# A change to a kernel

A Trainium2 kernel in raw Bass. Each change is traced through the code before it is run; then its result is given, and at the end why.

## The inputs

From the reference program:

~~~python
D_MODEL = 1024
BATCH = 1
SEQ = 512
DEPTH = 2
DEC_BATCH = 8
DEC_SEQ = 8
PAST_LEN = 2048
PAGE_SIZE = 128
D_MIX = D_MODEL
HEAD_DIM = 64
D_ATTN = D_MIX // 2
N_HEADS_A = D_ATTN // HEAD_DIM
ROPE_THETA = 500000.0
IDX_HEADS = 8
IDX_DIM = 64
TOPK_MAX = 256
Q_BLOCK = 128
D_POOL = D_MIX // 4
POOL_WINDOWS = (2, 4, 8, 16)
N_POOL_GROUPS = len(POOL_WINDOWS)
POOL_GROUP_DIM = D_POOL // N_POOL_GROUPS
POOL_STATE = max(POOL_WINDOWS) - 1
D_SGU = D_MIX - D_ATTN - D_POOL
SGU_HEADS = 4
SGU_HEAD_DIM = D_SGU // SGU_HEADS
CHUNK = 128
EPS = 1e-6
NEG_INF = -1e30
IN_SPLIT = (D_ATTN, D_ATTN, D_ATTN, IDX_HEADS * IDX_DIM, IDX_DIM, IDX_HEADS, D_ATTN,
            D_POOL, D_POOL, D_SGU, D_SGU, D_SGU)
IN_OFFSETS = tuple(int(o) for o in np.cumsum(IN_SPLIT)[:-1])
D_IN = int(sum(IN_SPLIT))
kernel_name = 'hybrid_dsa_pool_sgu_decode_step'
_drawn_inputs = setup_inputs
def setup_inputs(seed: int = 0) -> dict:
    key = jax.random.key(seed)
    ks = jax.random.split(key, 16)
    f32 = jnp.float32
    n_pages = PAST_LEN // PAGE_SIZE
    n_used = DEC_BATCH * n_pages
    n_pool = (n_used * 5) // 4
    page_table = jax.random.permutation(ks[0], n_pool)[:n_used].reshape(DEC_BATCH, n_pages).astype(jnp.int32)
    nrm = lambda k, s: jax.random.normal(k, s, f32)
    x_prompt = nrm(ks[1], (BATCH, SEQ, D_MODEL))
    x_sample = nrm(ks[2], (DEC_BATCH, DEC_SEQ, D_MODEL))
    cache_k = nrm(ks[3], (DEPTH, n_pool, PAGE_SIZE, N_HEADS_A, HEAD_DIM))
    cache_v = nrm(ks[4], (DEPTH, n_pool, PAGE_SIZE, N_HEADS_A, HEAD_DIM))
    cache_kidx = nrm(ks[5], (DEPTH, n_pool, PAGE_SIZE, IDX_DIM))
    state_pool = nrm(ks[6], (DEPTH, DEC_BATCH, POOL_STATE, D_POOL))
    norm_pre = 1.0 + 0.05 * nrm(ks[7], (DEPTH, D_MODEL))
    w_in = nrm(ks[8], (DEPTH, D_MODEL, D_IN)) * D_MODEL ** -0.5
    pool_w = nrm(ks[9], (DEPTH, N_POOL_GROUPS, POOL_GROUP_DIM, POOL_GROUP_DIM)) * POOL_GROUP_DIM ** -0.5
    pool_scale = 1.0 + 0.1 * nrm(ks[10], (DEPTH, D_POOL))
    sgu_w = nrm(ks[11], (DEPTH, SGU_HEADS, CHUNK, CHUNK)) * CHUNK ** -0.5
    sgu_b = 1.0 + 0.05 * nrm(ks[12], (DEPTH, SGU_HEADS, CHUNK))
    sgu_norm = 1.0 + 0.05 * nrm(ks[13], (DEPTH, D_SGU))
    w_out = nrm(ks[14], (DEPTH, D_MIX, D_MODEL)) * D_MIX ** -0.5
    norm_post = 1.0 + 0.05 * nrm(ks[15], (DEPTH, D_MODEL))
    return {'x_prompt': x_prompt, 'x_sample': x_sample, 'cache_k': cache_k, 'cache_v': cache_v,
            'cache_kidx': cache_kidx, 'state_pool': state_pool, 'page_table': page_table,
            'norm_pre': norm_pre, 'w_in': w_in, 'pool_w': pool_w, 'pool_scale': pool_scale,
            'sgu_w': sgu_w, 'sgu_b': sgu_b, 'sgu_norm': sgu_norm, 'w_out': w_out, 'norm_post': norm_post}
def setup_inputs(seed=0):
    import zlib
    import numpy as np
    out = dict(_drawn_inputs(seed))
    spreads = {}
    factors = {}
    for name, (base, spread) in spreads.items():
        noise = np.random.default_rng([zlib.crc32(name.encode()), seed]).standard_normal(out[name].shape)
        drawn = base * np.exp(spread * noise) if base else spread * noise
        out[name] = __import__('jax').numpy.asarray(drawn.astype(out[name].dtype))
    for name, factor in factors.items():
        out[name] = (out[name] * factor).astype(out[name].dtype)
    return out
~~~

## The kernel

This version passes the check below. Parts that the changes do not touch are left out, as marked.

~~~python
from contextlib import ExitStack
import numpy as np
import concourse.bass as bass
from concourse import mybir
F32 = mybir.dt.float32
I32 = mybir.dt.int32
BF16 = mybir.dt.bfloat16
ALU = mybir.AluOpType
ACT = mybir.ActivationFunctionType
AX_X = mybir.AxisListType.X
D = 1024
DEPTH = 2
SEQ = 512
NB, TQ = 8, 8
PAST = 2048
PAGE = 128
NPG = PAST // PAGE
H, HD = 8, 64
# ... lines 19 to 25 left out
P = 128
NS = NB * TQ
NROW = SEQ + NS
PT_TILES = SEQ // P
ST = PT_TILES
RTO = (ST, 0, 1, 2, 3)
RTP = (0, 1, 2, 3, ST)
# ... lines 33 to 35 left out
PAIRS = NB // 2
NCH = NPG // 4
# ... lines 38 to 48 left out
def _pack():
    parts = []
# ... lines 51 to 61 left out
    for rt in range(PT_TILES):
# ... lines 63 to 70 left out
    for w in WINDOWS:
        inside = (s <= t) & (s > t - w)
        band.append(inside / w - (s == t))
        first = inside / np.minimum(w, t + 1) - (s == t)
        band0.append(first[:, :16])
        prev.append((((s - P) > t - w) / w)[:, :16])
        sb, sj = np.divmod(np.arange(NB * NSTATE), NSTATE)
        tb, tt = np.divmod(np.arange(NS), TQ)
        st_.append((sb[:, None] == tb[None]) & (sj[:, None] - NSTATE > tt[None] - w))
        st_[-1] = st_[-1] / w
        same = tb[:, None] == tb[None]
        new.append((same & (tt[:, None] <= tt[None]) & (tt[:, None] > tt[None] - w)) / w - np.eye(NS))
# ... lines 83 to 92 left out
    sp, sh, sr, sq = pr // 32, (pr // 16) % 2, (pr // TQ) % 2, pr % TQ
    own_new = (sh == 1)[:, None] & (b_[None] == (2 * sp + sr)[:, None]) & (t_[None] <= sq[:, None])
# ... lines 95 to 97 left out
    add("ownhead", ((pr[:, None] // TQ) % (H // 2) == np.arange(H // 2)[None]) * 1.0)
    own_row = (pr[:, None] // NS == np.arange(16)[None] // TQ) & (pr[:, None] % TQ == np.arange(16)[None] % TQ)
    half = (pr // (NS // 2)) % 2
    add("target", np.concatenate([own_row & (half == e)[:, None] for e in range(2)], 1) * 1.0)
    add("spread", (np.arange(P)[:, None] == t_[None]) * 1.0)
    add("block", (b_[:, None] == b_[None]) * 1.0)
    return np.concatenate(parts, 1)
CONSTS = _pack()
_ROW = np.arange(P)
SELECTORS = np.concatenate([(((_ROW // 16) % 2 == t)[:, None] & (((_ROW // TQ) % 2)[:, None] == (_ROW // NS)[None])
                             & ((_ROW % TQ)[:, None] == (_ROW % TQ)[None])) for t in range(2)], 1).astype(np.float32)
_BIT = (1 << np.arange(BITS - 1, -1, -1)).astype(np.int32)
_FLIP = np.concatenate([_BIT[:-1] ^ _BIT[1:], _BIT[-1:]])
BIT_TABLE = np.tile(np.concatenate([_BIT, _FLIP])[None], (P, 1))
HPAIRS = [(i, c) for i in range(PT_TILES) for c in range(NC4)]
# ... lines 113 to 119 stand in the diff
    tiles += [("z", l, "qi", rt) for rt in range(PT_TILES)]
    for name in ("q", "k", "v"):
        tiles += [("z", l, name, rt) for rt in RTO]
    for name in ("uv", "ga", "xg"):
        tiles += [("z", l, name, rt) for rt in RTP]
# ... lines 125 to 239 stand in the diff
    no, count = {}, {}
    for s in STEPS:
        no[s] = count.get(s[0], 0)
        count[s[0]] = no[s] + 1
    return no, count
NO, COUNT = _ordinals()
PAGES = [s for s in STEPS if s[0] == "K" or s[0] == "V" and s[3] < NCH]
PAGE_NO = {s: n for n, s in enumerate(PAGES)}
TILES_OF = {}
for _s in STEPS:
    if _s[0] == "z":
        TILES_OF.setdefault((_s[1], CHUNK[_s[2]][0]), []).append(_s)
    elif _s[0] == "out":
        TILES_OF.setdefault((_s[1], len(CHUNKS) + _s[3]), []).append(_s)
CHUNK_OF = {t: n for n, ts in TILES_OF.items() for t in ts}
def _act_uses(s):
    kind, l = s[:2]
    if kind in ("z", "T", "kip", "K", "snew", "turn", "out"):
# ... lines 258 to 261 left out
def _dve_uses(s):
    kind = s[0]
    if kind in ("qis", "kis", "whx", "sgus", "H", "mk", "yo", "pl", "sg", "py", "gT", "gaS", "yT"):
        return [s]
    if kind in ("xT", "L"):
# ... lines 267 to 269 left out
ACT_NO = {u: n for n, u in enumerate(ACT_USES)}
ACT_FULL = {u: sum(v[0] != "K" for v in ACT_USES[:n + 1]) for n, u in enumerate(ACT_USES)}
def _dve_banks():
    bank, before, last, n = {}, {}, {2: None, 3: None, 6: None}, 0
    scoring, scored, last6 = True, {}, {}
    order = [2, 3, 6]
    layer = 0
    for s in STEPS:
        if s[0] == "S" and s[2:] == (0, 0):
            scoring, layer = True, s[1]
            last6[layer] = last[6]
        for u in _dve_uses(s):
            b = next(b for b in order if b != 6 or not scoring)
            order.remove(b)
            order.append(b)
            bank[u], before[u], last[b], scored[u] = b, last[b], n, layer
            n += 1
        if s[0] == "H" and s[2] == 2:
# ... lines 288 to 290 left out
DVE_NO = {u: n for n, u in enumerate(DVE_USES)}
DVE_BANK, DVE_BEFORE, DVE_SCORED, BANK6_LAST = _dve_banks()
HEAD_TURNS = [s for s in STEPS if s[0] == "P"]
KI_NO = {s[1::2]: n for n, s in enumerate(s for s in STEPS if s[0] == "rope" and s[2] == "ki")}
# ... lines 295 to 302 left out
def build(nc, x_prompt, x_sample, k_pages_t, v_pages_n, kidx_t, state_pool, page_order, norm_pre_t, w_in, pool_w,
# ... lines 304 to 307 left out
    with ExitStack() as ctx:
# ... lines 309 to 312 left out
        bank = [ctx.enter_context(nc.psum_tensor(f"bank{i}", [P, 512], F32)) for i in range(8)]
# ... lines 314 to 328 left out
        V = vt[:, :].rearrange("p (t d) -> p t d", t=5)
# ... lines 330 to 343 left out
        ZB = zb[:, :].rearrange("p (t d) -> p t d", t=5)
# ... lines 345 to 348 left out
        SHC = [sh[:, i * PAST:(i + 1) * PAST] for i in range(2)]
        SHN = [sh[:, 2 * PAST + i * NS:2 * PAST + (i + 1) * NS] for i in range(2)]
# ... lines 351 to 357 left out
        KX = [gr[:, 0:PAST], gr[:, PAST:2 * PAST], sh[:, 0:PAST], sh[:, PAST:2 * PAST]]
        GA = gr[:, 0:2560].rearrange("p (t d) -> p t d", t=5)
# ... lines 360 to 364 left out
        KINT = small[:, 512:576]
# ... lines 366 to 368 left out
        def const(name, parts=P):
# ... lines 370 to 387 left out
        wt = sb("wt", 4 * P)
# ... lines 389 to 421 left out
        ki_in, odd_in = sem("indexer_keys_in"), sem("odd_indexer_keys_in")
        act_keys_in = sem("scalar_indexer_keys_in")
# ... lines 424 to 439 left out
        out_full, od_ready = sem("sample_out_full"), sem("own_heads_ready")
# ... lines 441 to 464 left out
        def load_keys(eng, kind, l, pair, par, arrived, parts=range(NCH)):
            for j in parts:
                nos = nc.values_load_multi_w_load_instructions(
                    table[0:1, pair * 32 + j * 8:pair * 32 + j * 8 + 8], engines=(kind,), min_val=0, max_val=n_pool - 1,
                    skip_runtime_bounds_check_because="page_table names pages of the pool")[1]
                for u in range(2):
                    for e in range(2):
                        c0 = j * 512 + (u * 2 + e) * PAGE
                        eng.dma_start(KX[pair][par * HD:(par + 1) * HD, c0:c0 + PAGE],
                                      kidx_t[l, bass.ds(nos[u * 4 + par * 2 + e], 1), :, :].rearrange("o d n -> (o d) n"))\
                            .then_inc(arrived, 16)
        def keys_free(eng, l, pair):
            if l == 0:
                return
            if pair < 2:
                eng.wait_ge(dve_free, max(dve_emptied("gT", l - 1, 3), dve_emptied("yT", l - 1, ST), dve_emptied("gaS", l - 1)))
            else:
                eng.wait_ge(act_full, act_filled("turn", l - 1, 3, NCH))
                eng.wait_ge(dve_full, dve_filled("yo", l - 1, 3))
        @block.sync
        def _(sp):
            sp.dma_start(table[0:1, :], page_order).then_inc(table_in, 16)
            for rt in RTO:
                sp.dma_start(X[rt][0:rows(rt), :], x_rows(x_prompt, x_sample, rt)).then_inc(x_in[rt], 16)
            sp.wait_ge(table_in, 16)
            def page_nos(q, n):
                return nc.values_load_multi_w_load_instructions(
                    table[0:1, bass.ds(q, n)], engines=(mybir.EngineType.SP,), min_val=0, max_val=n_pool - 1,
                    skip_runtime_bounds_check_because="page_table names pages of the pool")[1]
            def load_groups(cache, l, nos, used):
                for gi in range(4):
                    if used is not None:
                        sp.wait_ge(group_used, used + gi)
                    for e in range(2):
                        sp.dma_start(PG[2 * gi + e], cache[l, bass.ds(nos[2 * gi + e], 1), :, :].rearrange("o p n -> p (o n)"))\
                            .then_inc(group_in[gi], 16)
# ... lines 501 to 507 stand in the diff
                    if first == 0:
                        load_groups(cache, l, page_nos(pair * 32, 8), None)
                    with sp.Fori(1 if first == 0 else 0, NCH) as m:
                        load_groups(cache, l, page_nos(m * 8 + pair * 32, 8), m * 4 + (4 * first - 3))
        @block.gpsimd
        def _(pool):
            n_id = CONST["ident"][1]
            def load_w(l, i):
                n = l * NW + i
                if n >= 2:
                    lw, iw = divmod(n - 2, NW)
                    pool.wait_ge(act_full, act_filled(*TILES_OF[lw, iw][-1]))
# ... lines 520 to 528 left out
            def load_small(l):
# ... lines 530 to 534 left out
                pool.dma_start(stt_[0:NB * NSTATE, :], state_pool[l].rearrange("b s d -> (b s) d")).then_inc(small_in, 16)
# ... lines 536 to 546 left out
            for pair in (2, 3):
                load_keys(pool, mybir.EngineType.Pool, 0, pair, 1, odd_in)
            pool.wait_ge(pw_zeroed, 1)
            load_small(0)
            for s in STEPS:
# ... lines 552 to 556 left out
                if kind == "rope" and s[2] == "ki":
# ... lines 558 to 561 left out
                elif kind == "rope" and s[2] == "k":
# ... lines 563 to 567 left out
                elif kind == "z" and s[2] == "v":
# ... lines 569 to 572 left out
                    pool.dma_start(dst, V[0:rows(rt), rt, :]).then_inc(st_v, 16)
# ... lines 574 to 584 left out
                elif kind == "xl":
                    rt = s[2]
                    if rt in (0, 1):
                        pool.wait_ge(dve_free, dve_emptied("L", l, 2, NC4 - 1, 1))
                        pool.wait_ge(rs_free, done("pi", l, 3, NC4 - 1))
                    else:
                        pool.wait_ge(smax_ready, done("mx", l, PAIRS - 1))
# ... lines 592 to 598 left out
                elif kind == "gpost":
                    pool.wait_ge(dve_full, dve_filled("pl", l, 2))
# ... lines 601 to 603 left out
                elif kind == "ldsmall" and l + 1 < DEPTH:
                    pool.wait_ge(dve_free, max(dve_emptied("py", l, ST), dve_emptied("sg", l, ST)))
# ... lines 606 to 623 left out
        def _(act):
# ... lines 625 to 627 left out
            def copy_z(l, name, rt):
                m = rows(rt)
                if name == "kg":
                    if rt == (ST if l == 0 else 0) and l > 0:
                        act.wait_ge(st_cv, 16 * l)
                        act.wait_ge(x_new, done("res", l - 1, RES[-1]))
# ... lines 634 to 642 left out
                elif name == "v":
                    if rt == RTO[0] and l > 0:
                        act.wait_ge(st_v, 16 * 5 * l)
                        act.wait_ge(pv_done, l * NHP)
                        act.wait_ge(out_full, l * PAIRS)
# ... lines 648 to 650 left out
                elif name == "xg":
                    if rt == RTP[0]:
                        act.wait_ge(rs_free, done("pi", l, 3, NC4 - 1))
# ... lines 654 to 677 left out
            def copy_turned(l, name, rt):
                b = full("T", l, name, rt)
                if name == "q" and rt == ST:
                    for t in range(2):
                        for k in range(2):
                            part = slice(t * HD, (t + 1) * HD)
# ... lines 684 to 693 left out
            def norm(l, rt):
# ... lines 695 to 697 left out
                else:
                    act.wait_ge(x_new, done("res", l - 1, rt))
                    act.wait_ge(dve_full, dve_filled("pl", l - 1, 3))
                    act.wait_ge(st_xb, 16 * 9 * l)
                nc.scalar.activation(JUNK[0:m, :], X[rt][0:m, :], ACT.Square, accum_out=SS[0:m, rt:rt + 1]).then_inc(sq_done, 1)
                act.wait_ge(var_ready, done("norm", l, rt))
                nc.scalar.activation(RSTD[0:m, rt:rt + 1], VAR[0:m, rt:rt + 1], ACT.Sqrt).then_inc(rstd_in, 1)
            def copy_turned_weights(l, p, j):
                n = NO["turn", l, p, j]
                b = full("turn", l, p, j)
                if j >= 2:
                    act.wait_ge(group_used, page_used("V", l, p, j - 2))
                elif j == 1 and n >= 2:
                    act.wait_ge(out_full, NO["V", l, p, 0] // (NCH + 1))
                elif j == 0 and n >= 2:
                    lp, pp = (l, p - 1) if p > 0 else (l - 1, PAIRS - 1)
                    act.wait_ge(group_used, page_used("V", lp, pp, NCH - 1))
# ... lines 715 to 735 left out
            for s in STEPS:
# ... lines 737 to 739 left out
                elif kind == "keys":
                    pair, j = s[2:]
# ... lines 742 to 753 left out
                elif kind == "S":
                    j, p = s[2:]
                    w = 512 if j < 2 else NS
                    if j == 0 and p == 0 and l > 0:
                        act.wait_ge(out_full, l * PAIRS)
                    if j > 0 and p == 0:
                        act.wait_ge(dve_full, dve_filled("H", l, j - 1))
# ... lines 761 to 764 left out
                elif kind == "silu":
                    if s[2] == "ga":
                        act.wait_ge(act_free, max(act_emptied("z", l, "ga", rt) for rt in RTP))
                        nc.scalar.activation(GA[:, 0:PT_TILES, :], GA[:, 0:PT_TILES, :], ACT.Silu)
                        nc.scalar.activation(GA[0:NS, ST, :], GA[0:NS, ST, :], ACT.Silu).then_inc(silu_done, 1)
                    else:
                        act.wait_ge(act_free, max(act_emptied("z", l, "kg", rt) for rt in RTP))
# ... lines 772 to 783 left out
                elif kind == "K":
                    p, j = s[2:]
                    if j == NCH - 1 and p >= 2:
                        act.wait_ge(dve_full, dve_filled("yo", l, p - 2))
# ... lines 788 to 793 left out
                elif kind == "exp":
                    i = s[2] % 2
                    act.wait_ge(smax_ready, done("mx", *s[1:]))
# ... lines 797 to 808 left out
                elif kind == "E":
                    i, c = s[2:]
                    w = (i + 1) * P
                    act.wait_ge(nb_ready, done("L", l, i, c))
# ... lines 813 to 834 left out
        def _(dve):
            steps = [0]
            def then(ins):
                steps[0] += 1
                ins.then_inc(step, 1)
                dve.wait_ge(step, steps[0])
# ... lines 841 to 846 left out
            def rope(view, m, heads, rt, n):
# ... lines 848 to 859 left out
            def rope_step(l, name, rt):
                m = rows(rt)
                n = NO["rope", l, name, rt]
                dve.wait_ge(act_free, act_emptied("z", l, "kg" if name == "ki" else name, rt))
                if name == "ki":
                    ki = ZB[0:m, rt, 0:HD]
                    rope(ki, m, 1, rt, n).then_inc(roped, 1)
                    dve.wait_ge(roped, n + 1)
                    nc.vector.tensor_copy(ZB[0:m, rt, 128:192], ki)
                    nc.vector.tensor_copy(ZB[0:m, rt, 192:256], ki).then_inc(ki_doubled, 1)
                    return
                z = {"qi": ZA, "q": ZA, "k": ZB}[name]
                rope(z[0:m, rt, :], m, H, rt, n).then_inc(roped, 1)
                if name == "qi" and rt == ST:
# ... lines 874 to 876 left out
                    if l > 0:
                        dve.wait_ge(st_v, 16 * 5 * l)
                        dve.wait_ge(out_full, l * PAIRS)
# ... lines 880 to 882 left out
            def search(l, a, b):
# ... lines 884 to 888 left out
                if a == 0:
                    dve.wait_ge(dve_free, dve_emptied("H", l, 2))
# ... lines 891 to 899 left out
            def take(l):
# ... lines 901 to 920 left out
            def mask_piece(l, p, j):
                dve.wait_ge(act_free, act_emptied("K", l, p, j) if j < NCH else act_emptied("snew", l, p))
                b = full("mk", l, p, j)
                part = SHC[p % 2][:, j * 512:(j + 1) * 512] if j < NCH else SHN[p % 2]
# ... lines 925 to 927 left out
            def sample_max(l, p):
                i = p % 2
                dve.wait_ge(dve_free, dve_emptied("mk", l, p, NCH))
                then(nc.vector.tensor_reduce(MX5[i][:, 0:1], MX5[i], AX_X, ALU.max))
                nc.vector.tensor_scalar(MXN[:, i:i + 1], MX5[i][:, 0:1], -HD ** -0.5, None, ALU.mult).then_inc(smax_ready, 1)
            def own_heads(l, p):
                i = p % 2
                dve.wait_ge(exp_done, done("exp", l, p))
# ... lines 936 to 938 left out
                dve.wait_ge(out_full, l * PAIRS + p + 1)
                acc = acc_bank[:, i * DP:(i + 1) * DP].rearrange("p (h d) -> p h d", h=H // 2)
                nc.vector.scalar_tensor_tensor(OD[i].rearrange("p (h d) -> p h d", h=H // 2), acc, e,
                                               OWN.unsqueeze(2).to_broadcast([P, H // 2, HD]), ALU.mult, ALU.mult)\
                    .then_inc(od_ready, 1)
            def norm(l, rt):
                m = rows(rt)
                dve.wait_ge(sq_done, done("norm", l, rt))
                nc.vector.tensor_scalar(VAR[0:m, rt:rt + 1], SS[0:m, rt:rt + 1], 1.0 / D, EPS, ALU.mult, ALU.add)\
                    .then_inc(var_ready, 1)
                dve.wait_ge(rstd_in, done("norm", l, rt))
# ... lines 950 to 963 left out
            def prompt_logits(l, i, c):
# ... lines 965 to 974 left out
                dve.wait_ge(dve_free, dve_emptied("L", l, i, c, 1))
                nc.vector.tensor_scalar(NB_[:, n:n + 2], MXP[:, n:n + 2], -HD ** -0.5, None, ALU.mult).then_inc(nb_ready, 1)
            def scale_gates(l, i):
                dve.wait_ge(p_ready, done("E", l, i, NC4 - 1))
                dve.wait_ge(silu_done, done("silu", l, "ga"))
                then(nc.vector.reciprocal(SM[:, i * H:(i + 1) * H], SM[:, i * H:(i + 1) * H]))
                ga = GA[:, i, :].rearrange("p (h d) -> p h d", h=H)
                nc.vector.tensor_tensor(ga, ga, SM[:, i * H:(i + 1) * H].unsqueeze(2).to_broadcast([P, H, HD]), ALU.mult)\
                    .then_inc(gs_ready, 1)
            def row_stats(l, rt):
                m = rows(rt)
                dve.wait_ge(act_free, act_emptied("z", l, "uv", rt))
# ... lines 987 to 1001 left out
            def gate(l, rt):
# ... lines 1003 to 1009 left out
                dve.wait_ge(dve_free, dve_emptied("sg", l, rt))
                dve.wait_ge(silu_done, done("silu", l, "ys"))
                nc.vector.tensor_tensor(YS[0:m, rt, :], YS[0:m, rt, :], ZB[0:m, rt, 0:DP], ALU.mult).then_inc(y_ready, 1)
            def scale_pool(l, rt):
                m = rows(rt)
                dve.wait_ge(act_free, act_emptied("z", l, "xg", rt))
# ... lines 1016 to 1018 left out
            def residual(l, rt):
# ... lines 1020 to 1025 left out
                dve.wait_ge(ostd_in, done("res", l, rt))
# ... lines 1027 to 1036 left out
            for s in STEPS:
# ... lines 1038 to 1055 left out
                elif kind == "whx":
                    b = full(*s)
                    for t in range(2):
                        part = slice(t * HD, (t + 1) * HD)
# ... lines 1060 to 1064 left out
                elif kind == "qis":
                    b = full(*s)
                    for t in range(2):
                        part = slice(t * HD, (t + 1) * HD)
# ... lines 1069 to 1140 left out
                elif kind == "gT":
# ... lines 1142 to 1145 left out
                    dve.wait_ge(pv_done, done("PV", l, i, NC4 - 1))
# ... lines 1147 to 1154 left out
                elif kind == "pl":
# ... lines 1156 to 1158 left out
                    if rt != RTP[0]:
                        dve.wait_ge(dve_full, dve_filled("py", l, RTP[RTP.index(rt) - 1]))
# ... lines 1161 to 1170 left out
                elif kind == "gaS":
                    b = full(*s)
                    dve.wait_ge(dve_free, dve_emptied("yo", l, PAIRS - 1))
# ... lines 1174 to 1177 left out
        def _(pe):
# ... lines 1179 to 1200 left out
            def project_tile(l, name, rt):
# ... lines 1202 to 1207 left out
                pe.wait_ge(dve_free, dve_emptied("xT", l, rt, 1))
# ... lines 1209 to 1215 left out
            def k_step(l, p, j):
                s = PAGE_NO["K", l, p, j]
                bk = act_bank("K", l, p, j)
                for u in range(2):
                    two = []
                    for par in range(2):
                        gi = 2 * u + par
                        pe.wait_ge(group_in[gi], 32 * (s + 1))
                        two.append(pg[:, 2 * gi * DA:(2 * gi + 2) * DA].rearrange("p (e c n) -> p e c n", e=2, c=NC4))
                    for k in range(2):
                        for par in range(2):
                            for e in range(2):
                                r0 = par * NS + e * 32
                                mm = pe.matmul(bk[r0:r0 + 32, u * 256:(u + 1) * 256], QBX[:, 2 * e + k, 2 * p + par, :],
                                               two[par][:, :, 2 * e + k, :], start=(k == 0), stop=(k == 1),
                                               tile_position=(0, r0), skip_group_check=True)
                            if k == 1:
                                mm.then_inc(group_used, 1)
            def new_keys(l, p):
                bk = act_bank("snew", l, p)
                pe.wait_ge(act_free, act_emptied("T", l, "k", ST))
                for k in range(2):
                    for par in range(2):
                        for e in range(2):
                            r0 = par * NS + e * 32
                            mm = pe.matmul(bk[r0:r0 + 32, 0:NS], QBX[:, 2 * e + k, 2 * p + par, :],
                                           KNT[:, 2 * e + k, :], start=(k == 0), stop=(k == 1),
                                           tile_position=(0, r0), skip_group_check=True)
                mm.then_inc(act_full, 1)
            def v_step(l, p, j):
                n = NO["turn", l, p, j]
                pe.wait_ge(act_free, act_emptied("turn", l, p, j))
                if j == 0 and l * PAIRS + p >= 2:
                    pe.wait_ge(od_ready, l * PAIRS + p - 1)
                acc = acc_bank[:, (p % 2) * DP:(p % 2 + 1) * DP]
                if j < NCH:
                    s = PAGE_NO["V", l, p, j]
                    for u in range(2):
                        for par in range(2):
                            pe.wait_ge(group_in[2 * u + par], 32 * (s + 1))
                        for e in range(2):
                            for par in range(2):
                                gi = 2 * u + par
                                for g in range(2):
                                    r0 = par * NS + g * 32
                                    c0 = (u * 2 + e) * P + r0
                                    mm = pe.matmul(acc[r0:r0 + 32, :], RS[n % 2][:, c0:c0 + 32],
                                                   PG[2 * gi + e][:, g * DP:(g + 1) * DP],
                                                   start=(j == 0 and u == 0 and e == 0), stop=False,
                                                   tile_position=(0, r0), skip_group_check=True)
                                if e == 1:
                                    mm.then_inc(group_used, 1)
                else:
                    pe.wait_ge(act_free, act_emptied("z", l, "v", ST))
                    for par in range(2):
                        for g in range(2):
                            r0 = par * NS + g * 32
                            mm = pe.matmul(acc[r0:r0 + 32, :], RS[n % 2][0:NS, r0:r0 + 32],
                                           V[0:NS, ST, g * DP:(g + 1) * DP], start=False, stop=True,
                                           tile_position=(0, r0), skip_group_check=True)
                    mm.then_inc(out_full, 1)
            def turn(l, p, j):
                if j == 0:
                    pe.wait_ge(exp_done, done("exp", l, p))
                bk = act_bank("turn", l, p, j)
                if j < NCH:
                    for e in range(4):
                        c0 = j * 512 + e * P
                        t = pe.transpose(bk[:, e * P:(e + 1) * P], SHC[p % 2][:, c0:c0 + P], IDENT)
                else:
                    t = pe.transpose(bk[0:NS, 0:P], SHN[p % 2], IDENT)
                t.then_inc(act_full, 1)
            def scores(l, j, p):
# ... lines 1289 to 1297 stand in the diff
                if (j, p) == (0, 1) and l > 0:
                    pe.wait_ge(od_ready, l * PAIRS)
                    pe.wait_ge(dve_free, BANK6_LAST[l] + 1)
                if n >= 2:
                    pe.wait_ge(s_free, n - 1)
                for par in range(2):
                    part = slice(par * HD, (par + 1) * HD)
                    for t in range(2):
                        c0 = t * HK + j * 512
                        keys = KX[p][part, c0:c0 + 512] if j < 2 else KINT[part, :]
                        mm = pe.matmul(bank[4 + 2 * (p % 2) + par][t * HD:(t + 1) * HD, 0:w], QIS[part, p, :], keys,
                                       start=True, stop=True, tile_position=(par * HD, t * HD), skip_group_check=True)
                mm.then_inc(s_full, 1)
            def head_sums(l, j):
                w = 512 if j < 2 else NS
                b = dve_bank("H", l, j)
                pe.wait_ge(dve_free, dve_emptied("whx", l))
                for par in range(2):
                    for p in range(PAIRS):
                        if par == 0:
                            pe.wait_ge(s_free, done("S", l, j, p))
                        mm = pe.matmul(b[32 * p:32 * (p + 1), 0:w], WHX[:, par, p, :], RSX[2 * p + par][:, 0:w],
                                       start=(par == 0), stop=(par == 1), tile_position=(0, 32 * p), skip_group_check=True)
                mm.then_inc(dve_full, 1)
            def pooled(l, rt):
                m = rows(rt)
                b = dve_bank("pl", l, rt)
                pe.wait_ge(act_free, act_emptied("z", l, "xg", rt))
                for g in range(4):
                    part, c0 = slice((g % 2) * HD, (g % 2 + 1) * HD), (g // 2) * P
                    xb = ZA[0:m, rt, g * HD:(g + 1) * HD]
                    if rt == ST:
                        pe.matmul(b[part, c0:c0 + m], stt_[0:NB * NSTATE, g * HD:(g + 1) * HD], PSTATE[:, g, :],
                                  start=True, stop=False, skip_group_check=True)
                        mm = pe.matmul(b[part, c0:c0 + m], xb, PNEW[:, g, :], start=False, stop=True, skip_group_check=True)
                    elif rt == 0:
                        pe.matmul(b[part, c0:c0 + 16], xb, BAND0[:, g, :], start=True, stop=True, skip_group_check=True)
                        mm = pe.matmul(b[part, c0 + 16:c0 + P], xb, BAND[:, g, 16:P], start=True, stop=True,
                                       skip_group_check=True)
                    else:
                        pe.matmul(b[part, c0:c0 + P], xb, BAND[:, g, :], start=True, stop=False, skip_group_check=True)
                        mm = pe.matmul(b[part, c0:c0 + 16], ZA[:, rt - 1, g * HD:(g + 1) * HD], PREV[:, g, :],
                                       start=False, stop=True, skip_group_check=True)
                mm.then_inc(dve_full, 1)
            def prompt_values(l, i, c):
                m = NO["PV", l, i, c]
                pe.wait_ge(act_free, act_emptied("P", l, i, c, 1))
                if c == 0:
                    pe.wait_ge(act_free, act_emptied("z", l, "v", i))
                    if i >= 2:
                        pe.wait_ge(dve_free, dve_emptied("gT", l, i - 2))
                    else:
                        pe.wait_ge(pi_free, done("pi", l, 3, NC4 - 1))
                for kb in range(i + 1):
                    for t in range(2):
                        part = slice(t * HD, (t + 1) * HD)
# ... lines 1354 to 1360 left out
            for s in STEPS:
                kind, l = s[:2]
                if kind == "xT":
                    rt = s[2]
                    m = rows(rt)
                    pe.wait_ge(xn_ready, done("norm", l, rt))
# ... lines 1367 to 1374 left out
                elif kind == "T":
# ... lines 1376 to 1379 left out
                    pe.wait_ge(roped, done("rope", l, name, rt))
# ... lines 1381 to 1413 left out
                elif kind == "pi":
                    i, c = s[2:]
                    w = (i + 1) * P
                    if NO[s] % 12 == 0:
                        pe.wait_ge(s_free, last_s[l])
                        pe.wait_ge(act_free, max([act_emptied("kip", l)] + [act_emptied("T", l, "qi", r) for r in range(PT_TILES)]))
                    if NO[s] > 0:
                        pe.wait_ge(pi_free, NO[s])
                    for t in range(2):
                        part = slice(t * HD, (t + 1) * HD)
                        mm = pe.matmul(pvp_banks[t][:, 0:w], QIT[part, c, i * P:(i + 1) * P], KIP[part, 0:w], start=True, stop=True)
                    mm.then_inc(pi_full, 1)
                elif kind == "K":
                    if s[2:] == (0, 0):
                        pe.wait_ge(act_free, act_emptied("T", l, "q", ST))
# ... lines 1429 to 1444 left out
                elif kind == "yo":
                    p = s[2]
                    b = dve_bank(*s)
                    pe.wait_ge(od_ready, l * PAIRS + p + 1)
# ... lines 1449 to 1451 left out
                elif kind == "L":
                    i, c = s[2:]
                    w = (i + 1) * P
                    if c == 0:
                        pe.wait_ge(act_free, max(act_emptied("T", l, "q", i), act_emptied("T", l, "k", i)))
                    for t in range(2):
                        part = slice(t * HD, (t + 1) * HD)
                        b = dve_bank(*s, t)
                        pe.matmul(b[:, 0:w], QT[part, c, i * P:(i + 1) * P], KT[part, c, 0:w], start=True, stop=True).then_inc(dve_full, 1)
                elif kind == "P":
                    i, c = s[2:]
                    m = NO[s]
                    pe.wait_ge(p_ready, done("E", l, i, c))
# ... lines 1465 to 1471 left out
                elif kind == "gT":
                    i = s[2]
                    b = dve_bank(*s)
                    pe.wait_ge(gs_ready, done("gs", l, i))
# ... lines 1476 to 1478 left out
                elif kind == "gaS":
                    b = dve_bank(*s)
                    pe.wait_ge(silu_done, done("silu", l, "ga"))
# ... lines 1482 to 1484 left out
                elif kind == "sg":
# ... lines 1486 to 1488 left out
                    pe.wait_ge(vn_ready, done("vn", l, rt))
                    if rt == ST:
                        pe.wait_ge(dve_free, dve_emptied("sgus", l))
# ... lines 1492 to 1498 left out
                elif kind == "py":
# ... lines 1500 to 1502 left out
                    pe.wait_ge(dve_free, dve_emptied("pl", l, rt))
# ... lines 1504 to 1506 left out
                elif kind == "yT":
# ... lines 1508 to 1510 left out
                    pe.wait_ge(dve_free, dve_emptied("py", l, rt))
                    pe.wait_ge(y_ready, done("sg", l, rt))
# ... lines 1513 to 1516 left out
                elif kind == "out":
# ... lines 1518 to 1523 left out
                    pe.wait_ge(dve_free, dve_emptied("yT", l, rt))
                    pe.wait_ge(dve_free, dve_emptied("gaS", l) if rt == ST else dve_emptied("gT", l, rt))
# ... lines 1526 to 1537 left out
def kernel(**inputs):
# ... lines 1539 to 1557 left out
    for name, a in arrays.items():
        args.append(nc.dram_tensor(name, a.shape, _mybir.dt.from_np(a.dtype), kind="ExternalInput").ap())
    for i, shape in enumerate(_OUTS):
        args.append(nc.dram_tensor(f"out_{i}_dram", shape, F32, kind="ExternalOutput").ap())
    args.append(nc.dram_tensor("x_mid", [NROW, D], F32, kind="Internal").ap())
# ... lines 1563 to 1565 left out
~~~

## The check

Each version is built for the chip and then run in the instruction-level simulator with its race detector on. The run must end, and the outputs must be finite and agree with the reference within bounds. A version can fail by a data race, a semaphore race, a deadlock, NaN or inf, wrong values, a read of memory that it has not written, or a refusal by the build. The simulator fills memory that was never written with NaN and refuses most reads of bytes that still belong to an earlier tile.

## Change 1, to the kernel above

~~~diff
--- before.py
+++ after.py
@@ -113,7 +113,9 @@
 PAGE_SEQ = (("K", 0), ("K", 1), ("V", 0), ("K", 2), ("V", 1), ("K", 3), ("V", 2), ("V", 3))
 OUTS = ((0, 0), (0, 1), (1, 0), (1, 1), (2, 0), (2, 1), (3, 0), (ST, 0), (3, 1), (ST, 1))
 RES = (0, 1, 2, 3, ST)
-KEY_STEPS = [("keys", 1, pair, j) for pair in (2, 3, 0, 1) for j in range(NCH)]
+KEY_STEPS = [("keys", 1, pair, j) for pair in (0, 1) for j in range(NCH)]
+PLACES = [12, 13, 14, 16, 17, 18, 19, 20, 22, 23, 24, 25] + list(range(26, 46))
+PI_PLACES = [(n, part) for n in (18, 19, 20, 21, 22, 23) for part in (0, 2)]
 def _layer(l):
     tiles = [("z", l, "kg", rt) for rt in (RTO if l == 0 else RTP)]
     tiles[1 if l == 0 else 5:1 if l == 0 else 5] = [("z", l, "qi", ST)]
@@ -125,115 +127,118 @@
     at = {t[2:]: n for n, t in enumerate(tiles)}
     n_out = len(tiles)
     tiles += [("out", l, rt, j) for rt, j in OUTS]
-    after = [[] for _ in tiles]
-    def put(n, *steps):
-        after[n].extend((s[0], l) + s[1:] for s in steps)
+    slots = [([], [], [], []) for _ in tiles]
+    FRONT, PAGE_, MID, END = range(4)
+    def put(n, part, *steps, layer=l):
+        slots[n][part].extend((s[0], layer) + s[1:] for s in steps)
     pre = []
     if l == 0:
         pre = [("norm", 0, ST), ("norm", 0, 0), ("xT", 0, ST), ("norm", 0, 1), ("xT", 0, 0), ("norm", 0, 2), ("xT", 0, 1)]
-        put(0, ("norm", 3), ("xT", 2))
-        put(1, ("xT", 3))
+        put(0, FRONT, ("norm", 3), ("xT", 2))
+        put(1, FRONT, ("xT", 3))
         for n, (pair, j) in enumerate((pair, j) for pair in (0, 1) for j in range(NCH)):
-            put(1 + n // 2, ("keys", pair, j))
+            put(1 + n // 2, END, ("keys", pair, j))
     else:
-        after[0] += [("xT", l, 3), ("norm", l, ST)]
-        after[1] += [("xT", l, ST)]
-        for n in range(6):
-            after[n // 2].append(KEY_STEPS[10 + n])
+        put(0, FRONT, ("xT", 3), ("norm", ST))
+        put(1, FRONT, ("xT", ST))
+        for n, s in enumerate(KEY_STEPS[4:]):
+            put(n, END, s[:1] + s[2:])
     for (name, rt), n in at.items():
         if name in ("kg", "qi", "q", "k"):
-            put(n, ("rope", "ki" if name == "kg" else name, rt))
-        if name == "uv":
-            put(n, ("ln", rt))
-    put(at["kg", ST], ("wexp",))
-    put(at["kg", ST] + 1, ("kis",), ("whx",))
-    put(at["qi", ST] + 1, ("qis",))
-    put(9, ("kip",))
+            put(n, FRONT, ("rope", "ki" if name == "kg" else name, rt))
+    put(at["kg", ST], FRONT, ("wexp",))
+    put(at["kg", ST] + 1, FRONT, ("kis",), ("whx",))
+    put(at["qi", ST] + 1, FRONT, ("qis",))
+    put(9, FRONT, ("kip",))
     for rt in range(PT_TILES):
-        put(at["qi", rt] + 1, ("T", "qi", rt))
-    put(10, ("wt",))
-    put(11, ("sgus",))
-    s0 = 6
-    put(s0, *[("S", 0, p) for p in range(PAIRS)])
-    put(s0 + 1, ("H", 0), *[("S", 1, p) for p in range(PAIRS)])
-    put(s0 + 2, ("H", 1), *[("S", 2, p) for p in range(PAIRS)])
-    put(s0 + 3, ("H", 2))
+        put(at["qi", rt] + 1, FRONT, ("T", "qi", rt))
+    s0 = 7 if l == 0 else 6
+    put(s0, MID, *[("S", 0, p) for p in range(PAIRS)])
+    put(s0 + 1, MID, ("H", 0), *[("S", 1, p) for p in range(PAIRS)])
+    put(s0 + 2, MID, ("H", 1), *[("S", 2, p) for p in range(PAIRS)])
+    put(s0 + 3, FRONT, ("H", 2))
+    put(s0 + 3, MID, ("wt",))
+    put(s0 + 4, MID, ("sgus",))
     for name in ("q", "k"):
         for rt in RTO:
-            put(at[name, rt] + 1, ("T", name, rt))
-    put(14, ("silu", "ys"))
+            put(at[name, rt] + 1, FRONT, ("T", name, rt))
+    put(14, END, ("silu", "ys"))
     a = 0
     for n, k in enumerate((3, 4, 4, 4, 4, 4, 4, 4)):
-        put(9 + n, ("srch", a, a + k))
+        put(s0 + 3 + n, END, ("srch", a, a + k))
         a += k
-    places = list(range(12, 20)) + [21, 22, 23, 24, 26, 27, 28, 29] + list(range(30, 46))
+    put(s0 + 11, FRONT, ("take",))
     turns = [("turn", p, j) for p in range(PAIRS) for j in range(NCH + 1)]
     t = 0
+    places = list(PLACES)
     for kind, p in PAGE_SEQ:
         for j in range(NCH):
             n = places.pop(0)
             if kind == "V":
                 if (p, j) == (0, 0):
-                    put(n - 1, turns[0])
+                    put(n - 1, END, turns[0])
                     t = 1
-                put(n, turns[t], ("V", p, j))
+                put(n, PAGE_, turns[t], ("V", p, j))
                 t += 1
                 if j == NCH - 1:
-                    put(n, *turns[t:t + 1])
+                    put(n, PAGE_, *turns[t:t + 1])
                     t += 1
-                    put(n, ("V", p, NCH), ("od", p))
-                    put(n + 1, ("yo", p))
+                    put(n, MID, ("V", p, NCH), ("od", p))
+                    put(n + 1, MID, ("yo", p))
             else:
-                put(n, ("K", p, j))
+                put(n, PAGE_, ("K", p, j))
                 if j == NCH - 1 and p >= 2:
-                    put(n, ("snew", p))
-                    put(n + 1, *[("mk", p, jj) for jj in range(NCH + 1)], ("mx", p), ("exp", p))
-    put(17, ("take",), ("snew", 0), ("snew", 1))
-    put(19, *[("mk", 0, j) for j in range(NCH + 1)], ("mx", 0), ("exp", 0))
-    put(20, *[("mk", 1, j) for j in range(NCH + 1)], ("mx", 1), ("exp", 1))
+                    put(n, MID, ("snew", p))
+                    put(n + 1, MID, *[("mk", p, jj) for jj in range(NCH + 1)], ("mx", p), ("exp", p))
+    put(17, MID, ("snew", 0), ("snew", 1))
+    put(19, END, *[("mk", 0, j) for j in range(NCH + 1)], ("mx", 0), ("exp", 0))
+    put(20, END, *[("mk", 1, j) for j in range(NCH + 1)], ("mx", 1), ("exp", 1))
     pairs = [(i, c) for i in range(1, PT_TILES) for c in range(NC4)]
-    for m, (i, c) in enumerate(pairs):
-        put(18 + m // 2, ("pi", i, c))
+    for (n, part), (i, c) in zip(PI_PLACES, pairs):
+        put(n, part, ("pi", i, c))
+    for m, (i, c) in enumerate(HPAIRS):
+        n = 25 + m if m < 4 else 26 + m
+        put(n, END, ("L", i, c), ("E", i, c))
+        put(n + 1, MID, ("P", i, c))
+        put(n + 2, MID, ("PV", i, c))
     a = 0
     for n, k in enumerate((3, 3, 3, 3, 2, 2)):
-        put(24 + n, ("psel", a, a + k))
+        put(24 + n, END, ("psel", a, a + k))
         a += k
-    put(29, ("pmask",))
-    for m, (i, c) in enumerate(HPAIRS):
-        n = 25 + m if m < 4 else 26 + m
-        put(n, ("L", i, c), ("E", i, c))
-        put(n + 1, ("P", i, c))
-        put(n + 2, ("PV", i, c))
-    put(30, ("lnr",), ("vn", 0), ("vn", 1))
-    put(31, ("vn", 2), ("vn", 3), ("vn", ST))
+    put(29, END, ("pmask",))
+    for rt in RTP:
+        put(at["uv", rt], END, ("ln", rt))
+    put(30, FRONT, ("lnr",))
+    put(30, END, ("vn", 0), ("vn", 1))
+    put(31, END, ("vn", 2), ("vn", 3), ("vn", ST))
     for n, rt in enumerate(RTP):
-        put(32 + n, ("sg", rt))
-        put(at["xg", rt] + 1, ("pl", rt))
-        put(at["xg", rt] + 2, ("py", rt))
-        put(at["xg", rt] + 3, ("yT", rt))
-    put(34, ("silu", "ga"))
-    put(35, ("gs", 0), ("gT", 0))
-    put(37, ("gs", 1), ("gT", 1))
-    put(41, ("gs", 2), ("gT", 2))
-    put(44, ("gs", 3), ("gT", 3))
-    put(38, ("xl", 0), ("xl", 1), ("gpost",))
-    put(43, ("ldsmall",))
-    put(43, ("xl", ST), ("xl", 2), ("xl", 3))
-    put(46, ("gaS",))
+        put(32 + n, END, ("sg", rt))
+        put(at["xg", rt] + 1, FRONT, ("pl", rt))
+        put(at["xg", rt] + 2, FRONT, ("py", rt))
+        put(at["xg", rt] + 3, FRONT, ("yT", rt))
+    put(34, END, ("silu", "ga"))
+    for i, n in enumerate((35, 36, 39, 42)):
+        put(n, FRONT, ("gs", i))
+    for i, n in enumerate((36, 37, 40, 44)):
+        put(n, FRONT, ("gT", i))
+    put(38, END, ("xl", 0), ("xl", 1), ("gpost",))
+    put(43, END, ("ldsmall",), ("xl", ST), ("xl", 2), ("xl", 3))
+    put(46, END, ("gaS",))
     if l + 1 < DEPTH:
-        for n in range(10):
-            after[45 + n // 2].append(KEY_STEPS[n])
+        for n in range(4):
+            put(46 + n, END, KEY_STEPS[n][:1] + KEY_STEPS[n][2:], layer=l + 1)
     last = {rt: n_out + max(m for m, o in enumerate(OUTS) if o[0] == rt) for rt in RTP}
     for rt in RES:
-        put(last[rt], ("res", rt))
+        put(last[rt], MID, ("res", rt))
         if l + 1 < DEPTH and rt != ST:
-            after[last[rt] + 1].append(("norm", l + 1, rt))
+            put(last[rt] + 1, MID, ("norm", rt), layer=l + 1)
             if rt != 3:
-                after[last[rt] + 2].append(("xT", l + 1, rt))
+                put(last[rt] + 2, FRONT, ("xT", rt), layer=l + 1)
     steps = pre
-    for t, more in zip(tiles, after):
+    for t, parts in zip(tiles, slots):
         steps.append(t)
-        steps += more
+        for part in parts:
+            steps += part
     return steps
 STEPS = [s for l in range(DEPTH) for s in _layer(l)]
 def _ordinals():
@@ -501,7 +506,8 @@
             for l in range(DEPTH):
                 for pair in (2, 3, 0, 1):
                     keys_free(sp, l, pair)
-                    load_keys(sp, mybir.EngineType.SP, l, pair, 0, ki_in)
+                    for par in range(2 if l > 0 and pair >= 2 else 1):
+                        load_keys(sp, mybir.EngineType.SP, l, pair, par, ki_in)
                 for n, (phase, pair) in enumerate(PAGE_SEQ):
                     cache = k_pages_t if phase == "K" else v_pages_n
                     first = (l * len(PAGE_SEQ) + n) * NCH
@@ -1289,9 +1295,9 @@
                 n = NO["S", l, j, p]
                 w = 512 if j < 2 else NS
                 if (j, p) == (0, 0):
-                    pe.wait_ge(ki_in, 16 * NB // 2 * NPG * (l + 1))
+                    pe.wait_ge(ki_in, 16 * (4 + 6 * l) * NPG)
                     pe.wait_ge(odd_in, 16 * 2 * NPG)
-                    pe.wait_ge(act_keys_in, 16 * (2 + 4 * l) * NPG)
+                    pe.wait_ge(act_keys_in, 16 * 2 * (l + 1) * NPG)
                     pe.wait_ge(dve_free, max(dve_emptied("qis", l), dve_emptied("kis", l)))
                     if l > 0:
                         pe.wait_ge(dve_free, max(dve_emptied("gT", l - 1, 2), dve_emptied("gT", l - 1, 3)))
~~~

### Trace

1. Hunks, in order.
 - `KEY_STEPS` drops pairs 2 and 3. `PLACES` and `PI_PLACES` are new tile indices for page steps and `pi`.
 - `_layer`: `after` becomes four parts per tile (FRONT, PAGE_, MID, END). Scoring in layer 0 moves from tile 6 to 7, `srch` and `take` follow, and `ln`, `gs`, `gT`, `L`/`E` and `psel` move. This touches PE, ACT, DVE and Pool order, the bank rotations and the ordinals `ACT_NO` and `DVE_NO`.
 - SP: for l>0 and pair>=2 it loads both parities into `KX[2]`, `KX[3]` (`sh`) on `ki_in`.
 - `scores`: new totals for `ki_in` and `act_keys_in`.

2. Tile indices. Layer 0: kg ST 0, qi ST 1, kg 2-5, qi 6-9, q 10-14, k 15-19, v 20-24, uv 25-29, ga 30-34, xg 35-39, out 40-49. Layer 1: kg 0-4, qi ST 5, the rest equal. The largest index put is 49 (`put(46 + n, ...)` with n=3, and norm 3 at 48+1), and there are 50 slots. No index error.

3. Do the semaphore totals match? One `load_keys` call over `range(NCH)` issues 4*2*2 = 16 = NPG DMAs, 16 each. SP: layer 0 has 4 calls; layer 1 has pairs 2 and 3 twice and 0 and 1 once, 6 calls. `16 * (4 + 6 * l) * NPG` is 1024, then 2560. ACT, if each keys step is one odd-parity chunk as the old total 2+4l implies: 8 steps per layer, 2*NPG DMAs. `16 * 2 * (l + 1) * NPG` is 512, then 1024. Pool's `odd_in` stays 512. Every wait is for the full total so far. The Trainium skill, "DMA: Bandwidth & Descriptors", warns that intermediate values do not say which bytes landed. Could a layer 1 increment meet the layer 0 wait? SP's layer 1 pair 2 loads wait for `act_filled("turn", 0, 3, NCH)`, and ACT's come after tile 46, both long after PE passed that wait. Closed.

4. Can SP now overwrite partitions 64-127 of `sh` too early? `keys_free` waits for the last turn of pair 3 and for `yo` 3. `SHC` holds K copies, masks, then exp; `turn` waits `exp_done` and reads all partitions. The turn for pair 2 is earlier on PE. So `eng.wait_ge(act_full, act_filled("turn", l - 1, 3, NCH))` covers both halves.

5. ACT's keys for pair 0 begin at tile 46. The guard names gT 3 (44 FRONT), yT ST (42 FRONT) and gaS (46 END). Is gaS before the keys step? `put(46, END, ("gaS",))` runs before `put(46 + n, END, KEY_STEPS...)` on the same list, so yes. Pair 1 follows at layer 1 tiles 0-3, before S at 6. The ACT call of `keys_free` itself is in lines left out; SP uses this guard for the same columns.

6. Deadlock. All engines but SP walk STEPS, so a wait is safe when it names an earlier step. PLACES has 12+20 = 32 entries for 32 page steps. K0: 12,13,14,16. K1: 17-20. V0: 22-25. K2: 26-29. V1: 30-33. K3: 34-37. V2: 38-41. V3: 42-45. SP's order is PAGE_SEQ, the same as PAGES.
 - T q ST is at 11 FRONT, K(0,0) at 12. T k ST is at 16 FRONT, snew at 17 MID.
 - mk 0 at 19 END follows K(0,3) at 16; mk 1 at 20 END follows K(1,3) at 20 PAGE_.
 - `take` is at 18 FRONT in layer 0 and 17 in layer 1; the last `srch` is at 17 END or 16 END. Both precede mk 0.
 - turn(0,0) at 21 END follows exp 0. turn(1,0) at 25 follows exp 1 at 20. turn(2,0) at 33 follows exp 2 at 30. turn(3,0) at 41 follows exp 3 at 38.
 - K(2,3) at 29 waits yo 0, at 26. K(3,3) at 37 waits yo 1, at 34.

7. `SHC` reuse: K(2,0) at 26 writes the buffer that turn(0,3) at 24 read. ACT handles that turn's full bank before it reaches K(2,0), which implies PE's reads ended. K(3,0) at 34 follows turn(1,3) at 32 likewise. SHN: snew 2 at 29 follows turn(0,4) at 25. `RS`: turn(1,1) at 30 waits out_full of pair 0 (V(0,4), 25 MID); turn(3,1) at 42 waits for pair 2 at 41 MID. Closed by `copy_turned_weights`.

8. Scoring. In layer 0, `scores` has no BANK6_LAST wait. Could a DVE use of bank 6 be live at S(0,1)? Uses before S(0,0) at 7 MID are the ten xT halves, kis, whx and qis, in that order. S(0,0) waits for qis emptied, hence for all thirteen. Layer 1 waits `BANK6_LAST[l] + 1` explicitly. H 2 is at s0+3 FRONT and sgus at s0+4 MID, so sgus stays after scoring ends. The first search waits H 2 emptied, in the same tile's FRONT.

9. Prompt part. Twelve pi steps fill 18-23, FRONT and MID; `take` was put into 18 FRONT first. psel starts at 24.
 - L/E for i=0 are at 25-28, now before psel of the same tile; pmask at 29 END still precedes L(1,0) at 30 END.
 - gT 0 at 36 FRONT precedes PV(2,0) at 36 MID, which waits for it. gT 1 at 37 precedes PV(3,0) at 40 MID. PV(2,3) at 39 MID precedes gT 2 at 40; PV(3,3) at 43 MID precedes gT 3 at 44 FRONT.
 - gs 0 at 35 follows silu ga at 34 END; gs 3 at 42 follows E(3,3) at 41 END. Outs 40, 42, 44, 46 each follow their gT, and out ST at 47 follows gaS.
 - Slot 37 FRONT holds py 0 then pl 1, as pl 1's wait needs. xl 0 at 38 END follows L(2,3) at 37 END; gpost follows pl 2 at 38 FRONT.

10. Layer seam: norm 0, 1, 2 at 42, 44, 46 MID; xT at 43, 45, 47 FRONT; res 0, 1, 2 at 41, 43, 45 MID. Norm 3 is at 49 MID, then res ST. Layer 1 runs xT 3, norm ST, xT ST before their kg tiles. xT(1,0) follows the last xg tile, 39.

11. Does moving snew ahead of `take` in layer 0 (17 MID against 18 FRONT) clash? snew fills `SHN`, a separate part of `sh` behind both `SHC`. The body of `take` is left out, so its scratch is undecided; no printed alias of `SHN` ties it to search. Likewise DVE scratch shared by psel, ln and L stays on one in-order queue. In-order alone does not make reads safe there; the VectorE page of the Trainium skill says a same-engine read after write needs a semaphore, and the printed helper `then` supplies that inside a group.

12. Weighing: no printed wait names a later step, the new totals equal the new increments, and each overwrite has an ordering. The riskiest new access is SP's write of the odd half of `KX[2]` and `KX[3]` in layer 1, closed by the `act_full` wait in `keys_free`. What remains is scratch in left-out lines around the reordered DVE steps. The forecast is a pass.

Verdict before the run: it passes the check (chance of passing: 83 in 100).

### Result

The version failed with a data race.

~~~text
PsumBankConflict: PSUM bank conflict (core 0): PE WRITE(bank7) and the earlier DVE READ(bank7) both use PSUM bank 7, partitions 0-31, and nothing orders them: the earlier instruction is DVE instruction #686 and engine PE is only synchronized with DVE instructions through #683.
Prior Instruction I-6778 : DVE TensorScalarPtr wait:S[sample_out_full]>=3 out=[dt.float32@sh_set+1536:[[4224, 128], [1, 256]]] in=[dt.float32@bank7_set:[[512, 128], [1, 256]], dt.float32@sst_set+12:[[16, 128], [1, 1]], dt.float32@cst_set+1769:[[1933, 128], [1, 4], [0, 64]]] op0=AluOpType.mult reverse0=False op1=AluOpType.mult reverse1=False apply_transpose=False is_tensor_scalar_addr=False is_scalar_tensor_tensor=True is_tensor_tensor_scan=False negate_second_output=False  update:S[own_heads_ready]++1
Current Instruction I-10207 :  PE Matmult wait:S[page_group1_in]>=928 out=[dt.float32@bank7_set+256:[[512, 32], [1, 256]]] in=[dt.float32@pg_set:[[4096, 128], [1, 256]], dt.float32@rs_set+512:[[1024, 128], [1, 32]]] start_tensor_calc=True stop_tensor_calc=False tile_size=(128, 32) tile_position=(0, 0) 
~~~

## Trying a fix

The message pairs a PE matmul starting at column 256 of `bank7` with DVE's read of columns 0 to 255. The read waits for `sample_out_full` 3, so it is `own_heads(0, 2)`; PE's 928 is 32 * 29, page step 28, so it is V(0,3,0). There `v_step` waits only for `od_ready` 2, which frees its own half, not the bank. Before, yo 2 stood ahead of V(3,0) at tile 42, and its wait for `od_ready` 3 covered the read. `put(n + 1, MID, ("yo", p))` now puts it behind the PAGE_ step. A repair can make PE wait for the previous pair's read. Doing so in `v_step` serves both layers and keeps the new order; V(1,0) and V(2,0) still have yo 0 and yo 1 ahead.

~~~diff
--- before.py
+++ after.py
@@ -1252,6 +1252,6 @@
                 n = NO["turn", l, p, j]
                 pe.wait_ge(act_free, act_emptied("turn", l, p, j))
-                if j == 0 and l * PAIRS + p >= 2:
-                    pe.wait_ge(od_ready, l * PAIRS + p - 1)
+                if j == 0 and l * PAIRS + p >= 1:
+                    pe.wait_ge(od_ready, l * PAIRS + p)
                 acc = acc_bank[:, (p % 2) * DP:(p % 2 + 1) * DP]
                 if j < NCH:
~~~

V(0,3,0) now waits for `od_ready` 3, the increment of the very read in the message, and layer 1 waits for 7. No cycle arises: od 2 stands at tile 41 MID and needs only V(2,4), which PE issues earlier in that part. The next increment, od 3, follows V(3,4), so the count cannot be met early. What remains is a second fault after tile 42 or in layer 1 that this stop hid; the printed waits show none. Chance of passing: 80 in 100.

The patched version passed the check.

The run confirms that the added order ends the conflict and that nothing else stops this version in the simulator; the patched version was not run on a chip. The patch cures the fault, keeps the new step order, and makes PE hold V(3,0), with the steps behind it, until DVE has made pair 2's read. The forecast's "needs only V(2,4)" is false: `own_heads` also waits for `exp_done`, though exp 2 is earlier, so no cycle follows from the printed waits; three lines of `own_heads` are left out, and for those only the run that ended speaks.

## Why change 1 failed

The deciding rule is in the Trainium skill's page on PSUM: two engines on one bank and quadrant collide even at disjoint columns. Before the change, the order of the steps protected these lines, not `v_step`: yo 2 entered list 42 before V(3,0). A chip would be harmed whenever the two accesses overlap in time, by an error and wrong data (not run).

The trace in hindsight. No step visited `acc_bank` or the line `pe.wait_ge(od_ready, l * PAIRS + p - 1)`. Step 7 followed reuse of `SHC`, `SHN` and `RS` only. Its out_full wait for pair 2 shows that PE finished the sum, not that DVE had read it.

Step 6 listed V2 at 38-41 and V3 at 42-45 but never placed yo 2 against V(3,0). The line `put(n + 1, MID, ("yo", p))` and the two halves of one bank in `acc_bank[:, (p % 2) * DP:(p % 2 + 1) * DP]` were both printed.

Step 12's "each overwrite has an ordering" is true of these bytes, since `od_ready` 2 puts V(3,0) after the read of its own half, but it is not enough for a PSUM bank. Its "What remains is scratch in left-out lines around the reordered DVE steps" was false, and so was the forecast: the trace tested waits for deadlock and buffers for bytes, but not a PSUM bank shared by column halves.

Step 4 also leaves `OD` out of what `SHC` holds: the message shows `own_heads` writing `OD[0]` at `sh_set+1536`, inside `KX[2]`. `OD[1]` likely lies in `sh` too (its line is left out). If so, the `act_full` wait that steps 4 and 12 name is too narrow: for pair 3 `OD[1]` is written and read after the last turn, and the `yo` wait in `keys_free` is needed beside it. Both waits are printed, so no race follows from this. The semaphore totals of step 3 hold.

To carry over. When a change reorders an engine's steps, find which earlier step's wait covered each weaker one, and test PSUM reuse by bank and quadrant: a wait sized for one column half does not protect against a reader of the other half.
